# A change to a kernel

A Trainium2 kernel in Tile for eight cores. Each change is traced through the code before it is run; then its result is given, and at the end why.

## The inputs

From the reference program:

~~~python
D_MODEL = 1024
BATCH = 1
SEQ = 1024
DEPTH = 1
GRID_W = 64
CTX_LEN = 256
A_HEAD_DIM = 64
A_HEADS = D_MODEL // A_HEAD_DIM
A_WIDTH = A_HEADS * A_HEAD_DIM
A_DECAY_LORA = 64
A_ICLR_LORA = 64
A_CONV = 3
R_QK_DIM = 256
R_HEADS = D_MODEL // R_QK_DIM
R_V_DIM = 2 * R_QK_DIM
R_QK_WIDTH = R_HEADS * R_QK_DIM
R_V_WIDTH = R_HEADS * R_V_DIM
R_CHUNK = 128
ROPE_BASE = 10000.0
NORM_EPS = 1e-6
A_GN_EPS = 64e-5
R_GN_EPS = 1e-5
L2_EPS = 1e-12
IN_SIZES = (3 * A_WIDTH, A_WIDTH, 2 * A_DECAY_LORA, 2 * A_ICLR_LORA,
            R_QK_WIDTH, R_QK_WIDTH, R_V_WIDTH, R_V_WIDTH, D_MODEL, D_MODEL)
N_IN = sum(IN_SIZES)
kernel_name = 'hybrid_rwkv7_retention_prefix_block'
_first_inputs = setup_float32
_narrow_inputs = setup_float32
~~~

The reference program's inputs, by name, type and shape, before any split over the cores:

~~~text
x: bfloat16 [1, 1024, 1024]
c: bfloat16 [1, 1024]
ctx: bfloat16 [1, 256, 1024]
c_ctx: bfloat16 [1024]
norm_w: bfloat16 [1, 1024]
ada_w: bfloat16 [1, 1024, 3072]
ada_b: bfloat16 [1, 3072]
w_in: bfloat16 [1, 1024, 12544]
a_conv: bfloat16 [1, 3, 3072]
a_w_up: bfloat16 [1, 2, 64, 1024]
a_w0: bfloat16 [1, 2, 1024]
a_a_up: bfloat16 [1, 2, 64, 1024]
a_a0: bfloat16 [1, 2, 1024]
a_k_k: bfloat16 [1, 1024]
a_k_a: bfloat16 [1, 1024]
a_r_k: bfloat16 [1, 16, 64]
a_ln_w: bfloat16 [1, 1024]
a_ln_b: bfloat16 [1, 1024]
a_w_out: bfloat16 [1, 1024, 1024]
r_decay: bfloat16 [1, 2, 4]
r_ln_w: bfloat16 [1, 2048]
r_ln_b: bfloat16 [1, 2048]
r_w_out: bfloat16 [1, 2048, 1024]
w_out: bfloat16 [1, 1024, 1024]
final_norm_w: bfloat16 [1024]
~~~

## The kernel

This version passes the check below. Parts that the changes do not touch are left out, as marked.

~~~python
import numpy as np
import ml_dtypes
import concourse.bass as bass
import concourse.tile as tile
from concourse import mybir
F32 = mybir.dt.float32
BF = mybir.dt.bfloat16
I32 = mybir.dt.int32
A = mybir.ActivationFunctionType
O = mybir.AluOpType
GROUPS = [list(range(8))]
E05 = float(np.exp(-0.5))
NK = 8
FILL = {'pm': 3.0, 'prep': 4.0, 'gram': 3.0, 'bkt': 1.0, 'inv': 0.4, 'bon': 1.0, 'x': 1.0, 'mt': 1.0, 'chain': 0.6, 'out': 3, 'pz': 4}
def input_shard_spec():
    every = ("core_a", "core_b", "hbm")
    return {
        "x": (None, every, None),
        "ctx": (None, every, None),
        "ada_w": (None, None, every),
        "ada_b": (None, every),
    }
def _consts():
    p = np.arange(128)[:, None] % 64
    c = np.arange(64)[None, :]
    ms = [(p < c) * 1.0, (p <= c) * 1.0, (p < c) * -1.0, (p <= c) * -1.0,
          (p > c) * 1.0, (p >= c) * 1.0, (p > c) * -1.0, (p >= c) * -1.0]
    masks = np.stack(ms + [(p == c) * 1.0], 1)
    t = np.arange(1024)
    f = 10000.0 ** (-np.arange(64, dtype=np.float32) / np.float32(64))
    ang = np.concatenate([f[:, None] * (t // 64)[None], f[:, None] * (t % 64)[None]], 0)
    rope = np.stack([np.cos(ang), np.sin(ang)], 1)
    pp = np.arange(128)
    sq = np.zeros((128, 4, 128))
    sq[:, 0] = np.eye(128)
    sq[:, 1] = (pp[:, None] // 64) == (pp[None] // 64)
    sq[:, 2] = 1.0
    sq[:, 3] = sq[:, 0] - sq[:, 1] / 64
    b = lambda a: np.ascontiguousarray(a.astype(ml_dtypes.bfloat16))
    par = np.arange(8) % 2
    sc = np.stack([256.0 + 384 * par, 1024.0 - 384 * par, -512.0 * par], 1).astype(np.float32)
    return b(masks), b(rope), b(sq), np.ascontiguousarray(sc)
def kernel(tc, ins, outs):
    nc = tc.nc
    V, S, G, PE = nc.vector, nc.scalar, nc.gpsimd, nc.tensor
    pid = nc.partition_id()
    hid = pid // 2
    par = pid % 2
    masks_d, rope_d, sq_d, off_d = [nc.inline_tensor(a, name=n) for a, n in zip(_consts(), ("cmasks", "crope", "csq", "coff"))]
    import contextlib
    with contextlib.ExitStack() as es:
        sb = es.enter_context(tc.sbuf_pool(name="sb", bufs=1))
        psm = es.enter_context(tc.psum_pool(name="psm", bufs=3))
        psr = es.enter_context(tc.psum_pool(name="psr", bufs=5))
        es.enter_context(tc.manual_schedule(engines={mybir.EngineType.PE}))
        cnt = [0]
        def T(shape, dt=BF, name=None, tag=None, bufs=None, pool=None):
            cnt[0] += 1
            kw = {}
            if tag: kw["tag"] = tag
            if bufs: kw["bufs"] = bufs
            return (pool or sb).tile(shape, dt, name=f"{name or tag}_{cnt[0]}", **kw)
        def H(i, shape=(128, 1280), dt=BF):
            return T(list(shape), dt, tag=f"h{i}")
        def Fs(i, shape=(128, 1280)):
            return T(list(shape), F32, tag=f"f{i}")
        def MM():
            return T([128, 512], F32, tag="mm", pool=psm)
        def RW(dt=F32):
            return T([128, 512] if dt == F32 else [128, 1024], dt, tag="rw", pool=psr)
        def bc(ap, shape):
            return ap.to_broadcast(shape)
        mhalf = T([128, 1], F32, name="mhalf")
        G.memset(mhalf[:], -0.5)
        def rsqrt(src, n, scale, eps):
            y = T([128, n], F32, tag=f"ny{n}", bufs=2)
            if n <= 4:
                V.tensor_scalar(out=y[:], in0=src, scalar1=scale, scalar2=eps, op0=O.mult, op1=O.add)
                G.tensor_tensor(out=y[:], in0=y[:], in1=bc(mhalf[:], [128, n]), op=O.pow)
                return y
            x = T([128, n], F32, tag=f"nx{n}", bufs=2)
            t = T([128, n], F32, tag=f"nt{n}", bufs=2)
            V.tensor_scalar(out=x[:], in0=src, scalar1=scale, scalar2=eps, op0=O.mult, op1=O.add)
            V.tensor_scalar(out=y[:].bitcast(I32), in0=x[:].bitcast(I32), scalar1=-0.5, scalar2=float(0x5F3759DF), op0=O.mult, op1=O.add)
            for _ in range(2):
# ... lines 86 to 88 left out
            return y
        def gather(pieces, stream=None):
            with tc.collective(replica_groups=GROUPS, shared_outs=[o for o, _ in pieces], sems=len(pieces), stream=stream) as cc:
                incs = [cc.remote_dma_broadcast_einops(o, i, remote_sem=sm, repeat="R p f -> S p R f") for (o, i), sm in zip(pieces, cc.sems)]
                for (o, _), sm, inc in zip(pieces, cc.sems, incs):
                    cc.wait_inc(sm, inc, acquire=[o])
        def alltoall(out, in_, stream=None):
            with tc.collective(replica_groups=GROUPS, shared_outs=[out], sems=1, stream=stream) as cc:
                (recv,) = cc.sems
                inc = cc.remote_dma_broadcast_einops(out, in_, remote_sem=recv, rearrange="R p S f -> S p R f")
                cc.wait_inc(recv, inc, acquire=[out])
        with tc.manual_schedule(engines={mybir.EngineType.DVE, mybir.EngineType.Activation, mybir.EngineType.Pool, mybir.EngineType.SP}):
# ... lines 101 to 121 left out
            def wtile(tag, n):
                return T([128, n * NK], tag=tag)
            def wload(t, o, parts, hold=None):
                n = sum(w for _, w in parts)
                v = t[:, NK * o:NK * (o + n)].rearrange("p (k n) -> p k n", k=NK)
                o = 0
                if hold is not None:
                    st = min(w for _, w in parts)
                    S.copy(out=v[0:1, 0, 0:n:st], in_=bc(hold, [1, n // st]))
                for off, w in parts:
                    dst = v[:, :, o:o + w]
                    nc.sync.dma_start(out=dst, in_=win[:, :, bass.ds(off, w)] if not isinstance(off, int) else win[:, :, off:off + w])
                    o += w
                return v
# ... lines 136 to 178 left out
            def xtr(hf):
                px, pc = RW(), RW()
                for k in range(4):
                    kk_ = 4 * hf + k
                    PE.matmul(px[:, 128 * k:128 * k + 128], lhsT=xt[:, 128 * kk_:128 * kk_ + 128], rhs=dgx[:, 0:128], start=True, stop=True)
                for k in range(4):
                    kk_ = 4 * hf + k
                    PE.matmul(pc[:, 32 * k:32 * k + 32], lhsT=ct[:, 128 * kk_:128 * kk_ + 128], rhs=dgx[0:32, 128:160], start=True, stop=True)
                S.copy(out=snd[:, 4 * hf:4 * hf + 4, 128:160], in_=pc[:, 0:128].rearrange("p (k t) -> p k t", k=4))
                V.tensor_copy(out=snd[:, 4 * hf:4 * hf + 4, 0:128], in_=px[:, 0:512].rearrange("p (k t) -> p k t", k=4))
            xtr(0)
            vps = RW(BF)
            PE.transpose(vps[:, 0:11], rowsM[:], ident[0:11, 0:11])
            V.tensor_copy(out=vE[:, 16:27], in_=vps[:, 0:11])
            pa = RW()
            for b in range(3):
                for k in range(NK):
                    PE.matmul(pa[:, 2 * b:2 * b + 2], lhsT=adw[:, k, 128 * b:128 * b + 128], rhs=sc[:, :, k], start=k == 0, stop=k == NK - 1)
            mo = T([128, 6], F32, name="mo")
            for b in range(3):
# ... lines 199 to 208 left out
            S.activation(lg[:, 0:2], dec[:], A.Exp)
            V.tensor_scalar(out=lg[:, 2:4], in0=lg[:, 0:2], scalar1=-1.0, scalar2=None, op0=O.mult)
            V.tensor_tensor(out=lg[:, 4:6], in0=lg[:, 2:4], in1=offs[:, 0:2], op=O.mult)
            vf = t12[:, 0:1408]
            tg = t12[:, 1408:2816]
            V.tensor_scalar(out=vf, in0=vi, scalar1=offs[:, 2:3], scalar2=None, op0=O.add)
            V.tensor_scalar(out=tg, in0=vf, scalar1=lg[:, 2:3], scalar2=None, op0=O.mult)
            S.copy(out=w10[0:1, 1024:1025], in_=xall[0:1, 0, 0, 0:1])
            wl = wload(w10, 128, [(4096, 256)])
            wr = wload(w10, 512, [(pid * 128, 128)])
            wv = wload(w10, 384, [(pid * 128 + 2048, 128)])
            nc.sync.dma_start(out=wup[:], in_=ins["a_w_up"][0].rearrange("d k c -> (d k) c")[:, mine])
            nc.sync.dma_start(out=aup[:], in_=ins["a_a_up"][0].rearrange("d k c -> (d k) c")[:, mine])
            masks = T([128, 9, 64], name="masks")
            nc.sync.dma_start(out=masks[:], in_=masks_d[:, :, :])
            w11 = wtile("W11", 640)
            wm = wload(w11, 384, [(pid * 128 + 10496, 128), (pid * 128 + 11520, 128)])
            mod = modall[:].rearrange("p r (j c) -> p (r j) c", j=3)
            s1 = T([128, 8, 2], F32, name="s1")
            V.scalar_tensor_tensor(out=s1[:], in0=mod[:, 8:16, :], scalar=1.0, in1=bc(vE[:, 19:27].unsqueeze(2), [128, 8, 2]), op0=O.add, op1=O.mult)
            sh = T([128, 8, 2], F32, name="sh")
            V.tensor_copy(out=sh[:], in_=mod[:, 0:8, :])
            gt = T([128, 8], F32, name="gt")
            V.tensor_scalar(out=gt[:], in0=mod[:, 16:24, 0], scalar1=0.25, scalar2=None, op0=O.mult)
            uT = T([128, NK, 1280], tag="U20")
            def modulate(ks):
                for k in ks:
                    for (o0, on, c0, cn_, b) in ((0, 1024, 0, 128, 0), (1024, 256, 128, 32, 1)):
                        dst = uT[:, k, o0:o0 + on].rearrange("p (r t) -> p r t", r=8)
                        src = xall[:, k // 4, :, 160 * (k % 4) + c0:160 * (k % 4) + c0 + cn_]
                        if k in (2, 6):
                            S.activation(dst, src, A.Identity, scale=s1[:, k, b:b + 1], bias=sh[:, k, b:b + 1])
                        else:
                            V.tensor_scalar(out=dst, in0=src, scalar1=s1[:, k, b:b + 1], scalar2=sh[:, k, b:b + 1], op0=O.mult, op1=O.add)
            modulate((0, 1, 2, 3))
            V.scalar_tensor_tensor(out=tg, in0=vf, scalar=lg[:, 1:2], in1=tg, op0=O.mult, op1=O.min)
# ... lines 245 to 251 left out
        vec = T([128, 50], F32, name="vec")
        col = lambda i, n=1: vec[:, i:i + n]
        XR = [(0, 512), (512, 512)]
        ALLR = XR + [(1024, 256)]
        def projg(lhs, ranges, cb):
            for t0, tn in ranges:
                ps = MM()
                for k in range(NK):
                    PE.matmul(ps[:, 0:tn], lhsT=lhs(k), rhs=uT[:, k, t0:t0 + tn], start=k == 0, stop=k == NK - 1)
                    if k % 2 and k < NK - 1:
                        yield tn / 512 * 0.54
                cb(ps[:, 0:tn], t0, tn)
                yield tn / 512 * 0.54
        def proj(lhs, ranges, cb):
            pss = [MM() for _ in ranges]
            for kh in range(2):
                for (t0, tn), ps in zip(ranges, pss):
                    for k in range(4 * kh, 4 * kh + 4):
                        PE.matmul(ps[:, 0:tn], lhsT=lhs(k), rhs=uT[:, k, t0:t0 + tn], start=k == 0, stop=k == NK - 1)
            for (t0, tn), ps in zip(ranges, pss):
                cb(ps[:, 0:tn], t0, tn)
# ... lines 273 to 276 left out
        def need(flag):
            while flag not in done:
                yield -1
        def pause(n):
            for _ in range(n):
                yield -1
        def filler():
            def gate(wt, c0, dst):
                def cb(ps, t0, tn):
                    th = T([128, 512], tag="gth", bufs=2)
                    S.activation(th[:], ps, A.Tanh, scale=0.5)
                    V.scalar_tensor_tensor(out=dst(t0), in0=th[:].rearrange("p (s t) -> p s t", t=128), scalar=1.0,
                                           in1=ps.rearrange("p (s t) -> p s t", t=128), op0=O.add, op1=O.mult)
                yield from projg(lambda k: wt[:, k, c0:c0 + 128], XR, cb)
# ... lines 291 to 347 left out
            ST = u2[:, 0:5]
# ... lines 349 to 446 left out
        flr = filler()
        def fill(us):
            while us > 0.2:
                c = next(flr, None)
                if c is None or c < 0:
                    return
                us -= c
        def cproj(pre, wt, with_ctx=True):
            for a, b in ((0, 1), (257, 258), (1282, 1284)):
                G.memset(pre[:, a:b], 0.0)
            proj(lambda k: wt[:, k, :], ALLR if with_ctx else XR, lambda ps, t0, tn: S.copy(out=pre[:, pad(t0):pad(t0) + tn], in_=ps))
        def taps(pre, y, q, with_ctx=True):
            for o0, i0, n in ([(0, 0, 256)] if with_ctx else []) + [(256, 257, 1024)]:
                dst = y[:, o0:o0 + n]
                V.tensor_scalar(out=dst, in0=pre[:, i0:i0 + n], scalar1=col(q), scalar2=None, op0=O.mult)
                for j in (1, 2):
                    V.scalar_tensor_tensor(out=dst, in0=pre[:, i0 + j:i0 + j + n], scalar=col(3 * j + q), in1=dst, op0=O.mult, op1=O.add)
# ... lines 464 to 470 left out
        V.tensor_copy(out=vec[:], in_=lps[:, 0:50])
        hv = T([128, 8], F32, name="hv")
        V.tensor_scalar(out=hv[:, 0:4], in0=col(9, 4), scalar1=0.5, scalar2=None, op0=O.mult)
        V.tensor_scalar(out=hv[:, 4:5], in0=col(14), scalar1=0.5, scalar2=None, op0=O.mult)
        V.tensor_scalar(out=hv[:, 5:6], in0=col(14), scalar1=-0.5, scalar2=1.0, op0=O.mult, op1=O.add)
        kc = H(0)
        taps(kpre, kc, 1)
        sq = H(9)
# ... lines 479 to 486 left out
        S.copy(out=los[:, 1, :], in_=pl[:, 160:320])
        hold = los[0:1, 1, 0:1]
        S.copy(out=w11[0:1, 0:2049:2048], in_=bc(hold, [1, 2]))
# ... lines 490 to 505 left out
        def spread(rs, n, dst):
            V.tensor_copy(out=dst[:].rearrange("p (c t) -> p c t", t=64), in_=bc(rs[:].unsqueeze(2), [128, n, 64]))
# ... lines 508 to 512 left out
        for c0, n in ((0, 4), (4, 4), (8, 2)):
# ... lines 514 to 518 left out
        SS, TA = [None] * 2, [None] * 2
        ch = lambda ap: ap.rearrange("p (c t) -> p c t", t=64)
        KB = T([128, 8, 1280], tag="KB")
        KR, BK, PC, kds, PP = [], [], [], [], []
        def prep_mm(d):
# ... lines 524 to 541 left out
            P = H(9 if d == 0 else 13, [128, 20, 66])
# ... lines 543 to 555 left out
        def prep_el(d):
# ... lines 557 to 564 left out
            if d == 0:
                taps(rpre, rc, 0, False)
            V.tensor_tensor(out=ch(kr[:, 1, :])[:, 4:20, :], in0=ch(rc[:])[:, 4:20, :], in1=P[:, 4:20, p0:p0 + 64], op=O.mult)
            V.tensor_tensor(out=bk[:, 1, :], in0=kd[:], in1=Pi[:], op=O.mult)
            KR.append(kr), BK.append(bk)
        prep_mm(0)
        fill(FILL["pm"])
        prep_mm(1)
        fill(FILL["pm"])
        prep_el(0)
        fill(FILL["prep"])
        vt = T([128, 10, 128], name="vt")
        def transp(src, dst, eng, neg=False):
            for g0 in (0, 5):
                ps = RW(BF)
                for i in range(5):
                    PE.transpose(ps[:, 128 * i:128 * i + 128], src(g0 + i), ident)
                v = ps[:, 0:640].rearrange("p (c n) -> p c n", n=128)
                if neg:
                    S.mul(out=dst(g0), in_=v, mul=-1.0)
                elif eng is V:
                    V.tensor_copy(out=dst(g0), in_=v)
                else:
                    S.copy(out=dst(g0), in_=v)
        Z, nB, Kt, X, E_, Mt, Nn, hist = [], [], [], [], [], [], [], []
        def bk_transp(d):
            b_, k_ = H(d, [128, 10, 128]), H(8 + d, [128, 10, 128])
            transp(lambda c: BK[d][:, 0, 128 * c:128 * c + 128], lambda g0: b_[:, g0:g0 + 5, :], S, neg=True)
            transp(lambda c: BK[d][:, 1, 128 * c:128 * c + 128], lambda g0: k_[:, g0:g0 + 5, :], S)
            nB.append(b_), Kt.append(k_)
        groups = [((d, h), [(d, h, cp) for cp in range(2, 10)]) for d in range(2) for h in range(2)]
        groups.insert(2, ("c", [(d, h, cp) for h in range(2) for d in range(2) for cp in range(2)]))
        J64 = [slice(0, 64), slice(64, 128)]
        NR, AK, MC = {}, {}, {}
        inv = T([128, 10240], tag="A20")
        akt = T([128, 4608], tag="W10")
        io, ao = [0], [0]
        def cut(t, o, n, **kw):
            a = t[:, o[0]:o[0] + n]
            o[0] += n
            return a
        def evac_mask(dst, src, mi, n, w):
            V.tensor_tensor(out=dst, in0=src, in1=bc(masks[:, mi:mi + w, :].unsqueeze(1), [128, n, w, 64]), op=O.mult)
        vc = H(2)
        for gi, (key, slots) in enumerate(groups):
            if gi == 1:
                prep_el(1)
            if gi == 2:
                taps(vpre, vc, 2)
                done.add("prep")
            w = 1 if key == "c" else 2
            NR[key] = cut(inv, io, 512 * (w + 1)).rearrange("p (s a t) -> p s a t", a=w + 1, t=64)
            AK[key] = cut(akt, ao, 512 * w).rearrange("p (s a t) -> p s a t", a=w, t=64)
            MC[key] = cut(inv, io, 512).rearrange("p (s t) -> p s t", t=64)
            for q in (0, 4):
                for kind, dst in ((0, NR[key]), (1, AK[key])):
                    ps = RW()
                    pv = ps[:, 0:256 * w].rearrange("p (s a t) -> p s a t", a=w, t=64)
                    for si in range(4):
                        d, h, cp = slots[q + si]
                        for j in range(2):
                            tk = slice(64 * (2 * cp + j), 64 * (2 * cp + j) + 64)
                            PE.matmul(pv[J64[j], si, :, :], lhsT=BK[d][J64[h], kind, tk], rhs=KR[d][J64[h], 0:w, tk], start=True, stop=True)
                    if kind == 1 and key != "c":
                        S.copy(out=dst[:, q:q + 4], in_=pv)
                        if q:
                            G.tensor_tensor(out=dst, in0=dst, in1=bc(masks[:, 4 * key[0]:4 * key[0] + 2, :].unsqueeze(1), [128, 8, 2, 64]), op=O.mult)
                        continue
                    if kind == 0 and key != "c":
                        V.tensor_tensor(out=dst[:, q:q + 4, 0, :], in0=pv[:, :, 0, :], in1=bc(masks[:, 4 * key[0] + 2:4 * key[0] + 3, :], [128, 4, 64]), op=O.mult)
                        S.copy(out=dst[:, q:q + 4, 2, :], in_=pv[:, :, 1, :])
                        if q:
                            G.tensor_tensor(out=dst[:, :, 2, :], in0=dst[:, :, 2, :], in1=bc(masks[:, 4 * key[0] + 3:4 * key[0] + 4, :], [128, 8, 64]), op=O.mult)
                        continue
                    for si in ((0, 2) if key == "c" else (0,)):
                        n = 2 if key == "c" else 4
                        d = slots[q + si][0]
                        mi = 4 * d + (2 if kind == 0 else 0)
                        o = dst[:, q + si:q + si + n]
                        if kind == 0:
                            o = o[:, :, 0:1] if w == 1 else o[:, :, 0:3:2]
                        evac_mask(o, pv[:, si:si + n], mi, n, w)
            for q0, qn in (((0, 4), (4, 4)) if key == "c" else ((0, 8),)):
                ps = RW()
                pv = ps[:, 0:64 * qn].rearrange("p (s t) -> p s t", t=64)
                for si in range(qn):
                    d, h, cp = slots[q0 + si]
                    for j in range(2):
                        tk = slice(64 * (2 * cp + j), 64 * (2 * cp + j) + 64)
                        PE.matmul(pv[J64[j], si, :], lhsT=KR[d][J64[h], 0, tk], rhs=BK[d][J64[h], 0, tk], start=True, stop=True)
                for si in ((0, 2) if key == "c" else (0,)):
                    n = 2 if key == "c" else 8
                    mi = 6 if slots[q0 + si][0] == 0 else 2
                    V.tensor_tensor(out=MC[key][:, q0 + si:q0 + si + n, :], in0=pv[:, si:si + n, :], in1=bc(masks[:, mi:mi + 1, :], [128, n, 64]), op=O.mult)
            V.tensor_tensor(out=NR[key][:, :, 1, :], in0=NR[key][:, :, 0, :], in1=bc(masks[:, 8:9, :], [128, 8, 64]), op=O.add)
            fill(FILL["gram"])
            if key in ((0, 1), (1, 1)):
                bk_transp(key[0])
                fill(FILL["bkt"])
        transp(lambda c: vc[:, 128 * c:128 * c + 128], lambda g0: vt[:, g0:g0 + 5, :], S)
        ci = 0
        for lvl in range(6):
            last = lvl == 5
            for key, slots in groups:
                nt, m = NR[key], MC[key]
                lo, hi = (0, 1) if lvl == 0 else (1, 2) if lvl >= 4 else (0, 2)
                pq = []
                for q in (0, 4):
                    ps = RW()
                    pv = ps[:].rearrange("p (s a t) -> p s a t", a=2, t=64)
                    for si in range(4):
                        for j in range(2):
                            PE.matmul(pv[J64[j], si, lo:hi, :], lhsT=m[J64[j], q + si, :], rhs=nt[J64[j], q + si, lo:hi, :], start=True, stop=True)
                    pq.append(pv)
                if not last:
                    pm = RW()
                    for si in range(8):
                        for j in range(2):
                            PE.matmul(pm[J64[j], 64 * si:64 * si + 64], lhsT=nt[J64[j], si, 0, :], rhs=m[J64[j], si, :], start=True, stop=True)
                for q, pv in zip((0, 4), pq):
                    if lvl:
                        V.tensor_tensor(out=nt[:, q:q + 4, 1, :], in0=pv[:, :, 1, :], in1=nt[:, q:q + 4, 1, :], op=O.add)
                    if lvl < 4:
                        S.copy(out=nt[:, q:q + 4, 0, :], in_=pv[:, :, 0, :])
                if not last:
                    if ci % 5 < 2:
                        V.tensor_copy(out=m[:], in_=pm[:].rearrange("p (s t) -> p s t", t=64))
                    else:
                        S.copy(out=m[:], in_=pm[:].rearrange("p (s t) -> p s t", t=64))
                ci += 1
                fill(FILL["inv"])
        bon = H(6, [128, 1024])
        bonv = H(7, [128, 1024])
        G.tensor_tensor(out=bon[:], in0=kds[0][:, 256:1280], in1=kds[1][:, 256:1280], op=O.add)
        V.scalar_tensor_tensor(out=bon[:], in0=rc[:, 256:1280], scalar=col(15), in1=bon[:], op0=O.mult, op1=O.mult)
        fill(FILL["bon"])
        for t0, tn in XR:
            ps = RW()
            PE.matmul(ps[:], lhsT=bd1, rhs=bon[:, t0:t0 + tn], start=True, stop=True)
            V.tensor_tensor(out=bonv[:, t0:t0 + tn], in0=ps[:], in1=vc[:, 256 + t0:256 + t0 + tn], op=O.mult)
        while "gates" not in done:
            fill(0.5)
        gAf = sh_["gA"][:].rearrange("p s t -> p (s t)")
        G.tensor_scalar(out=bonv[:], in0=bonv[:], scalar1=col(17), scalar2=None, op0=O.add)
        G.tensor_tensor(out=bonv[:], in0=bonv[:], in1=gAf, op=O.mult)
        G.tensor_scalar(out=gAf, in0=gAf, scalar1=col(16), scalar2=None, op0=O.mult)
        zt = T([128, 5120], tag="W11")
        for d in range(2):
            z = zt[:, 2560 * d:2560 * d + 2560].rearrange("p (c h a t) -> p c h a t", c=10, h=2, a=2)
            for g0 in (0, 5):
                ps = RW(BF)
                for i in range(5):
                    PE.transpose(ps[:, 128 * i:128 * i + 128], KR[d][:, 0, 128 * (g0 + i):128 * (g0 + i) + 128], ident)
                V.tensor_copy(out=z[:, g0:g0 + 5, :, 0, :], in_=ps[:, 0:640].rearrange("p (c h n) -> p c h n", h=2, n=64))
            Z.append(z)
            X.append(z)
            E_.append(H(10 + d, [128, 8, 2, 64]))
            Mt.append(H(12 + d, [128, 10, 2, 64]))
            Nn.append(Fs(d, [128, 10, 2, 64]))
            hist.append(H(2 + d, [128, 20, 64]))
        for key, slots in groups:
            ps = RW()
            for si, (d, h, cp) in enumerate(slots):
                for j in range(2):
                    PE.matmul(ps[J64[j], 64 * si:64 * si + 64], lhsT=AK[key][J64[j], si, 0, :], rhs=vt[J64[j], cp, 64 * h:64 * h + 64], start=True, stop=True)
            if key == "c":
                v = ps[:].rearrange("p (h d c t) -> p d c h t", h=2, d=2, c=2)
                for d in range(2):
                    for h in range(2):
                        S.copy(out=Z[d][:, 0:2, h, 1, :], in_=v[:, d, :, h, :])
            else:
                d, h = key
                S.copy(out=Z[d][:, 2:10, h, 1, :], in_=ps[:].rearrange("p (c t) -> p c t", t=64))
            fill(FILL['x'])
            for q in (0, 4):
                ps = RW()
                pv = ps[:].rearrange("p (s a t) -> p s a t", a=2, t=64)
                for si in range(4):
                    d, h, cp = slots[q + si]
                    for j in range(2):
                        PE.matmul(pv[J64[j], si, :, :], lhsT=NR[key][J64[j], q + si, 1, :], rhs=Z[d][J64[j], cp, h, :, :], start=True, stop=True)
                if key == "c":
                    for si in (0, 2):
                        d, h, cp = slots[q + si]
                        V.tensor_copy(out=X[d][:, 0:2, h], in_=pv[:, si:si + 2])
                else:
                    d, h = key
                    S.copy(out=X[d][:, 2 + q:6 + q, h], in_=pv)
        fill(FILL['x'])
        for d in range(2):
            for c0, n in ((0, 2), (2, 8)):
                for j in range(2):
                    pcv = PC[d][:].rearrange("p (c j) -> p c j", j=2)[:, c0:c0 + n, j:j + 1]
                    ps = RW()
                    for i in range(n):
                        cp = c0 + i
                        for h in range(2):
                            PE.matmul(ps[J64[h], 64 * i:64 * i + 64], lhsT=X[d][J64[j], cp, h, 0, :], rhs=nB[d][J64[j], cp, 64 * h:64 * h + 64], start=True, stop=True)
                    S.copy(out=Mt[d][:, c0:c0 + n, j, :], in_=ps[:, 0:64 * n].rearrange("p (c t) -> p c t", t=64))
                    fill(FILL['mt'])
                    ps = RW()
                    for i in range(n):
                        cp = c0 + i
                        for h in range(2):
                            PE.matmul(ps[J64[h], 64 * i:64 * i + 64], lhsT=Kt[d][J64[j], cp, 64 * h:64 * h + 64], rhs=vt[J64[j], cp, 64 * h:64 * h + 64], start=True, stop=False)
                            PE.matmul(ps[J64[h], 64 * i:64 * i + 64], lhsT=nB[d][J64[j], cp, 64 * h:64 * h + 64], rhs=X[d][J64[j], cp, h, 1, :], start=False, stop=True)
                    V.tensor_tensor(out=Nn[d][:, c0:c0 + n, j, :], in0=ps[:, 0:64 * n].rearrange("p (c t) -> p c t", t=64), in1=bc(pcv, [128, n, 64]), op=O.mult)
                    if c0 == 2:
                        ps = RW()
                        for i in range(n):
                            for h in range(2):
                                PE.matmul(ps[J64[h], 64 * i:64 * i + 64], lhsT=X[d][J64[j], c0 + i, h, 0, :], rhs=NR[(d, h)][J64[j], i, 2, :], start=True, stop=True)
                        V.tensor_tensor(out=E_[d][:, :, j, :], in0=ps[:].rearrange("p (c t) -> p c t", t=64),
                                        in1=KR[d][:, 1, 256:1280].rearrange("p (c j t) -> p c j t", j=2, t=64)[:, :, j, :], op=O.add)
        ov = Fs(2, [128, 8, 2, 64])
        for j in range(2):
            ps = RW()
            for i in range(8):
                cp = i + 2
                for h in range(2):
                    for d in range(2):
                        PE.matmul(ps[J64[h], 64 * i:64 * i + 64], lhsT=vt[J64[j], cp, 64 * h:64 * h + 64], rhs=AK[(d, h)][J64[j], i, 1, :], start=d == 0, stop=False)
                        PE.matmul(ps[J64[h], 64 * i:64 * i + 64], lhsT=X[d][J64[j], cp, h, 1, :], rhs=NR[(d, h)][J64[j], i, 2, :], start=False, stop=d == 1)
            S.copy(out=ov[:, :, j, :], in_=ps[:].rearrange("p (c t) -> p c t", t=64))
        done.add("ov")
        order = [list(range(20)), [3, 2, 1, 0] + list(range(19, 3, -1))]
        for i in range(19):
            if i:
                fill(FILL['chain'])
            for d in range(2):
                c, nx = order[d][i], order[d][i + 1]
                if i == 0:
                    V.tensor_copy(out=hist[d][:, nx, :], in_=Nn[d][:, c // 2, c % 2, :])
                    continue
                ps = RW()
                for h in range(2):
                    PE.matmul(ps[J64[h], 0:64], lhsT=masks[J64[h], 8, :], rhs=hist[d][J64[h], c, :], start=True, stop=False)
                for h in range(2):
                    PE.matmul(ps[J64[h], 0:64], lhsT=Mt[d][J64[h], c // 2, c % 2, :], rhs=hist[d][J64[h], c, :], start=False, stop=True)
                V.scalar_tensor_tensor(out=hist[d][:, nx, :], in0=ps[:, 0:64], scalar=PC[d][:, c:c + 1], in1=Nn[d][:, c // 2, c % 2, :], op0=O.mult, op1=O.add)
        po = [RW() for j in range(2)]
        for j in range(2):
            for i in range(8):
                for d in range(2):
                    for h in range(2):
                        PE.matmul(po[j][J64[h], 64 * i:64 * i + 64], lhsT=hist[d][J64[h], 2 * i + 4 + j, :], rhs=E_[d][J64[h], i, j, :], start=d == 0, stop=d == 1)
        ob = H(4, [128, 8, 2, 64])
        for j in range(2):
# ... lines 813 to 817 left out
        dds = []
        for hf, (t0, tn) in enumerate(XR):
            ps = RW()
            PE.matmul(ps[:], lhsT=cen, rhs=obf[:, t0:t0 + tn], start=True, stop=True)
            S.activation(d2[:, t0:t0 + tn], ps[:], A.Square)
            dds.append(ps)
        fill(FILL['out'])
        pn = RW()
        for c in range(8):
            PE.matmul(pn[:, 2 * c:2 * c + 2], lhsT=d2[:, 128 * c:128 * c + 128], rhs=sel2, start=True, stop=True)
# ... lines 828 to 868 left out
        V.tensor_tensor(out=fsum[:], in0=fs[:, 0:1], in1=fs[:, 1:2], op=O.add)
# ... lines 870 to 880 left out
~~~

## The check

Each version is built for the chip and then run in the instruction-level simulator with its race detector on. The run must end, and the outputs must be finite and agree with the reference within bounds. A version can fail by a data race, a semaphore race, a deadlock, NaN or inf, wrong values, a read of memory that it has not written, or a refusal by the build. The simulator fills memory that was never written with NaN and refuses most reads of bytes that still belong to an earlier tile. Tile gives a tile its slot at its first write; tiles of one tag take their slots in the order in which the code first writes them, while other ready work may be reordered; a deadlock over slots is found when the kernel is built.

## Change 1, to the kernel above

~~~diff
--- before.py
+++ after.py
@@ -11,7 +11,7 @@
 GROUPS = [list(range(8))]
 E05 = float(np.exp(-0.5))
 NK = 8
-FILL = {'pm': 3.0, 'prep': 4.0, 'gram': 3.0, 'bkt': 1.0, 'inv': 0.4, 'bon': 1.0, 'x': 1.0, 'mt': 1.0, 'chain': 0.6, 'out': 3, 'pz': 4}
+FILL = {'pm': 3.0, 'prep': 4.0, 'gram': 3.0, 'bkt': 1.0, 'inv': 0.4, 'bon': 1.0, 'x': 1.0, 'x2': 0.5, 'mt': 1.0, 'chain': 0.6, 'out': 3, 'pz': 4}
 def input_shard_spec():
     every = ("core_a", "core_b", "hbm")
     return {
@@ -39,14 +39,16 @@
     b = lambda a: np.ascontiguousarray(a.astype(ml_dtypes.bfloat16))
     par = np.arange(8) % 2
     sc = np.stack([256.0 + 384 * par, 1024.0 - 384 * par, -512.0 * par], 1).astype(np.float32)
-    return b(masks), b(rope), b(sq), np.ascontiguousarray(sc)
+    h32, p32, c32 = (np.arange(128)[:, None] // 32) % 2, np.arange(128)[:, None] % 32, np.arange(32)[None, :]
+    m32 = np.stack([(h32 == 0) * -1.0 + 0 * c32, (p32 < c32) * -1.0, (h32 == 1) * -1.0 + 0 * c32, (p32 > c32) * -1.0, (p32 == c32) * 1.0], 1)
+    return b(masks), b(rope), b(sq), b(m32), np.ascontiguousarray(sc)
 def kernel(tc, ins, outs):
     nc = tc.nc
     V, S, G, PE = nc.vector, nc.scalar, nc.gpsimd, nc.tensor
     pid = nc.partition_id()
     hid = pid // 2
     par = pid % 2
-    masks_d, rope_d, sq_d, off_d = [nc.inline_tensor(a, name=n) for a, n in zip(_consts(), ("cmasks", "crope", "csq", "coff"))]
+    masks_d, rope_d, sq_d, m32_d, off_d = [nc.inline_tensor(a, name=n) for a, n in zip(_consts(), ("cmasks", "crope", "csq", "cm32", "coff"))]
     import contextlib
     with contextlib.ExitStack() as es:
         sb = es.enter_context(tc.sbuf_pool(name="sb", bufs=1))
@@ -221,6 +223,8 @@
             nc.sync.dma_start(out=aup[:], in_=ins["a_a_up"][0].rearrange("d k c -> (d k) c")[:, mine])
             masks = T([128, 9, 64], name="masks")
             nc.sync.dma_start(out=masks[:], in_=masks_d[:, :, :])
+            m32 = T([128, 5, 32], name="m32")
+            nc.sync.dma_start(out=m32[:], in_=m32_d[:, :, :])
             w11 = wtile("W11", 640)
             wm = wload(w11, 384, [(pid * 128 + 10496, 128), (pid * 128 + 11520, 128)])
             mod = modall[:].rearrange("p r (j c) -> p (r j) c", j=3)
@@ -595,16 +599,28 @@
         groups = [((d, h), [(d, h, cp) for cp in range(2, 10)]) for d in range(2) for h in range(2)]
         groups.insert(2, ("c", [(d, h, cp) for h in range(2) for d in range(2) for cp in range(2)]))
         J64 = [slice(0, 64), slice(64, 128)]
-        NR, AK, MC = {}, {}, {}
+        B32 = [[slice(64 * j + 32 * b, 64 * j + 32 * b + 32) for b in range(2)] for j in range(2)]
+        NS, AK, MC, RM, VM = {}, {}, {}, {}, {}
         inv = T([128, 10240], tag="A20")
         akt = T([128, 4608], tag="W10")
         io, ao = [0], [0]
-        def cut(t, o, n, **kw):
+        def cut(t, o, n):
             a = t[:, o[0]:o[0] + n]
             o[0] += n
             return a
-        def evac_mask(dst, src, mi, n, w):
-            V.tensor_tensor(out=dst, in0=src, in1=bc(masks[:, mi:mi + w, :].unsqueeze(1), [128, n, w, 64]), op=O.mult)
+        def swapped(ap, b):
+            v = ap.rearrange("p (a t) -> p a t", a=2)
+            return v if b else v[:, ::-1, :]
+        def evac32(key, dst, pv, flip):
+            if key == "c":
+                dv = dst.rearrange("p (h d c) a t -> p d h c (a t)", h=2, d=2)
+                sv = pv.rearrange("p (h d c) a t -> p d h c (a t)", h=2, d=2)
+                for d in range(2):
+                    m = m32[:, 2 * (d ^ flip):2 * (d ^ flip) + 2, :].rearrange("p a t -> p (a t)").unsqueeze(1).unsqueeze(1)
+                    V.tensor_tensor(out=dv[:, d], in0=sv[:, d], in1=bc(m, [128, 2, 2, 64]), op=O.mult)
+            else:
+                d = key[0] ^ flip
+                V.tensor_tensor(out=dst, in0=pv, in1=bc(m32[:, 2 * d:2 * d + 2, :].unsqueeze(1), [128, 8, 2, 32]), op=O.mult)
         vc = H(2)
         for gi, (key, slots) in enumerate(groups):
             if gi == 1:
@@ -613,86 +629,88 @@
                 taps(vpre, vc, 2)
                 done.add("prep")
             w = 1 if key == "c" else 2
-            NR[key] = cut(inv, io, 512 * (w + 1)).rearrange("p (s a t) -> p s a t", a=w + 1, t=64)
+            NS[key] = cut(inv, io, 768).rearrange("p (s a t) -> p s a t", a=3, t=32)
+            MC[key] = cut(inv, io, 512).rearrange("p (s a t) -> p s a t", a=2, t=32)
+            VM[key] = cut(inv, io, 256).rearrange("p (s t) -> p s t", t=32)
             AK[key] = cut(akt, ao, 512 * w).rearrange("p (s a t) -> p s a t", a=w, t=64)
-            MC[key] = cut(inv, io, 512).rearrange("p (s t) -> p s t", t=64)
+            tk = lambda cp, j, b=None: slice(64 * (2 * cp + j), 64 * (2 * cp + j) + 64) if b is None else slice(64 * (2 * cp + j) + 32 * b, 64 * (2 * cp + j) + 32 * b + 32)
+            for flip, dst in ((0, NS[key][:, :, 0:2, :]), (1, MC[key])):
+                ps = RW()
+                pv = ps[:].rearrange("p (s a t) -> p s a t", a=2, t=32)
+                for si, (d, h, cp) in enumerate(slots):
+                    l, r = (BK[d][J64[h], 0], KR[d][J64[h], 0]) if flip == 0 else (KR[d][J64[h], 0], BK[d][J64[h], 0])
+                    for j in range(2):
+                        for b in range(2):
+                            PE.matmul(pv[B32[j][b], si, :, :], lhsT=l[:, tk(cp, j, b)], rhs=swapped(r[:, tk(cp, j)], b), start=True, stop=True)
+                evac32(key, dst, pv, flip)
+            V.tensor_tensor(out=NS[key][:, :, 2, :], in0=NS[key][:, :, 1, :], in1=bc(m32[:, 4:5, :], [128, 8, 32]), op=O.add)
+            fill(FILL["gram"] / 2)
             for q in (0, 4):
-                for kind, dst in ((0, NR[key]), (1, AK[key])):
-                    ps = RW()
-                    pv = ps[:, 0:256 * w].rearrange("p (s a t) -> p s a t", a=w, t=64)
-                    for si in range(4):
-                        d, h, cp = slots[q + si]
-                        for j in range(2):
-                            tk = slice(64 * (2 * cp + j), 64 * (2 * cp + j) + 64)
-                            PE.matmul(pv[J64[j], si, :, :], lhsT=BK[d][J64[h], kind, tk], rhs=KR[d][J64[h], 0:w, tk], start=True, stop=True)
-                    if kind == 1 and key != "c":
-                        S.copy(out=dst[:, q:q + 4], in_=pv)
-                        if q:
-                            G.tensor_tensor(out=dst, in0=dst, in1=bc(masks[:, 4 * key[0]:4 * key[0] + 2, :].unsqueeze(1), [128, 8, 2, 64]), op=O.mult)
-                        continue
-                    if kind == 0 and key != "c":
-                        V.tensor_tensor(out=dst[:, q:q + 4, 0, :], in0=pv[:, :, 0, :], in1=bc(masks[:, 4 * key[0] + 2:4 * key[0] + 3, :], [128, 4, 64]), op=O.mult)
-                        S.copy(out=dst[:, q:q + 4, 2, :], in_=pv[:, :, 1, :])
-                        if q:
-                            G.tensor_tensor(out=dst[:, :, 2, :], in0=dst[:, :, 2, :], in1=bc(masks[:, 4 * key[0] + 3:4 * key[0] + 4, :], [128, 8, 64]), op=O.mult)
-                        continue
-                    for si in ((0, 2) if key == "c" else (0,)):
-                        n = 2 if key == "c" else 4
+                ps = RW()
+                pv = ps[:, 0:256 * w].rearrange("p (s a t) -> p s a t", a=w, t=64)
+                for si in range(4):
+                    d, h, cp = slots[q + si]
+                    for j in range(2):
+                        PE.matmul(pv[J64[j], si, :, :], lhsT=BK[d][J64[h], 1, tk(cp, j)], rhs=KR[d][J64[h], 0:w, tk(cp, j)], start=True, stop=True)
+                if key == "c":
+                    for si in (0, 2):
                         d = slots[q + si][0]
-                        mi = 4 * d + (2 if kind == 0 else 0)
-                        o = dst[:, q + si:q + si + n]
-                        if kind == 0:
-                            o = o[:, :, 0:1] if w == 1 else o[:, :, 0:3:2]
-                        evac_mask(o, pv[:, si:si + n], mi, n, w)
-            for q0, qn in (((0, 4), (4, 4)) if key == "c" else ((0, 8),)):
+                        V.tensor_tensor(out=AK[key][:, q + si:q + si + 2], in0=pv[:, si:si + 2], in1=bc(masks[:, 4 * d:4 * d + 1, :].unsqueeze(1), [128, 2, 1, 64]), op=O.mult)
+                else:
+                    S.copy(out=AK[key][:, q:q + 4], in_=pv)
+            if w == 2:
+                G.tensor_tensor(out=AK[key], in0=AK[key], in1=bc(masks[:, 4 * key[0]:4 * key[0] + 2, :].unsqueeze(1), [128, 8, 2, 64]), op=O.mult)
+                RM[key] = cut(inv, io, 512).rearrange("p (s t) -> p s t", t=64)
                 ps = RW()
-                pv = ps[:, 0:64 * qn].rearrange("p (s t) -> p s t", t=64)
-                for si in range(qn):
-                    d, h, cp = slots[q0 + si]
+                for si, (d, h, cp) in enumerate(slots):
                     for j in range(2):
-                        tk = slice(64 * (2 * cp + j), 64 * (2 * cp + j) + 64)
-                        PE.matmul(pv[J64[j], si, :], lhsT=KR[d][J64[h], 0, tk], rhs=BK[d][J64[h], 0, tk], start=True, stop=True)
-                for si in ((0, 2) if key == "c" else (0,)):
-                    n = 2 if key == "c" else 8
-                    mi = 6 if slots[q0 + si][0] == 0 else 2
-                    V.tensor_tensor(out=MC[key][:, q0 + si:q0 + si + n, :], in0=pv[:, si:si + n, :], in1=bc(masks[:, mi:mi + 1, :], [128, n, 64]), op=O.mult)
-            V.tensor_tensor(out=NR[key][:, :, 1, :], in0=NR[key][:, :, 0, :], in1=bc(masks[:, 8:9, :], [128, 8, 64]), op=O.add)
-            fill(FILL["gram"])
+                        PE.matmul(ps[J64[j], 64 * si:64 * si + 64], lhsT=BK[d][J64[h], 0, tk(cp, j)], rhs=KR[d][J64[h], 1, tk(cp, j)], start=True, stop=True)
+                S.copy(out=RM[key], in_=ps[:].rearrange("p (s t) -> p s t", t=64))
+                G.tensor_tensor(out=RM[key], in0=RM[key], in1=bc(masks[:, 4 * key[0] + 3:4 * key[0] + 4, :], [128, 8, 64]), op=O.mult)
+            fill(FILL["gram"] / 2)
             if key in ((0, 1), (1, 1)):
                 bk_transp(key[0])
                 fill(FILL["bkt"])
         transp(lambda c: vc[:, 128 * c:128 * c + 128], lambda g0: vt[:, g0:g0 + 5, :], S)
+        BLK = [(j, b) for j in range(2) for b in range(2)]
         ci = 0
-        for lvl in range(6):
-            last = lvl == 5
+        for lvl in range(5):
             for key, slots in groups:
-                nt, m = NR[key], MC[key]
-                lo, hi = (0, 1) if lvl == 0 else (1, 2) if lvl >= 4 else (0, 2)
-                pq = []
-                for q in (0, 4):
-                    ps = RW()
-                    pv = ps[:].rearrange("p (s a t) -> p s a t", a=2, t=64)
-                    for si in range(4):
-                        for j in range(2):
-                            PE.matmul(pv[J64[j], si, lo:hi, :], lhsT=m[J64[j], q + si, :], rhs=nt[J64[j], q + si, lo:hi, :], start=True, stop=True)
-                    pq.append(pv)
-                if not last:
+                ns, m = NS[key], MC[key][:, :, 1, :]
+                lo, hi = (0, 1) if lvl == 0 else (1, 2) if lvl >= 3 else (0, 2)
+                ps = RW()
+                pv = ps[:].rearrange("p (s a t) -> p s a t", a=2, t=32)
+                for si in range(8):
+                    for j, b in BLK:
+                        r = B32[j][b]
+                        PE.matmul(pv[r, si, lo:hi, :], lhsT=m[r, si, :], rhs=ns[r, si, 1 + lo:1 + hi, :], start=True, stop=True, tile_position=(r.start, r.start))
+                if lvl < 4:
                     pm = RW()
+                    pmv = pm[:, 0:256].rearrange("p (s t) -> p s t", t=32)
                     for si in range(8):
-                        for j in range(2):
-                            PE.matmul(pm[J64[j], 64 * si:64 * si + 64], lhsT=nt[J64[j], si, 0, :], rhs=m[J64[j], si, :], start=True, stop=True)
-                for q, pv in zip((0, 4), pq):
-                    if lvl:
-                        V.tensor_tensor(out=nt[:, q:q + 4, 1, :], in0=pv[:, :, 1, :], in1=nt[:, q:q + 4, 1, :], op=O.add)
-                    if lvl < 4:
-                        S.copy(out=nt[:, q:q + 4, 0, :], in_=pv[:, :, 0, :])
-                if not last:
-                    if ci % 5 < 2:
-                        V.tensor_copy(out=m[:], in_=pm[:].rearrange("p (s t) -> p s t", t=64))
+                        for j, b in BLK:
+                            r = B32[j][b]
+                            PE.matmul(pmv[r, si, :], lhsT=ns[r, si, 1, :], rhs=m[r, si, :], start=True, stop=True, tile_position=(r.start, r.start))
+                if lvl:
+                    V.tensor_tensor(out=ns[:, :, 2, :], in0=pv[:, :, 1, :], in1=ns[:, :, 2, :], op=O.add)
+                if lvl < 3:
+                    S.copy(out=ns[:, :, 1, :], in_=pv[:, :, 0, :])
+                if lvl < 4:
+                    if ci % 3 == 0:
+                        V.tensor_copy(out=m, in_=pmv)
                     else:
-                        S.copy(out=m[:], in_=pm[:].rearrange("p (s t) -> p s t", t=64))
+                        S.copy(out=m, in_=pmv)
                 ci += 1
                 fill(FILL["inv"])
+        for key, slots in groups:
+            ps = RW()
+            pv = ps[:, 0:256].rearrange("p (s t) -> p s t", t=32)
+            for si in range(8):
+                for j, b in BLK:
+                    r, o = B32[j][1 - b], B32[j][b]
+                    PE.matmul(pv[o, si, :], lhsT=MC[key][r, si, 0, :], rhs=NS[key][r, si, 2, :], start=True, stop=True, tile_position=(r.start, o.start))
+            S.copy(out=VM[key], in_=pv)
+            fill(FILL["inv"])
         bon = H(6, [128, 1024])
         bonv = H(7, [128, 1024])
         G.tensor_tensor(out=bon[:], in0=kds[0][:, 256:1280], in1=kds[1][:, 256:1280], op=O.add)
@@ -741,8 +759,9 @@
                 pv = ps[:].rearrange("p (s a t) -> p s a t", a=2, t=64)
                 for si in range(4):
                     d, h, cp = slots[q + si]
-                    for j in range(2):
-                        PE.matmul(pv[J64[j], si, :, :], lhsT=NR[key][J64[j], q + si, 1, :], rhs=Z[d][J64[j], cp, h, :, :], start=True, stop=True)
+                    for j, b in BLK:
+                        r = B32[j][b]
+                        PE.matmul(pv[r, si, :, :], lhsT=NS[key][r, q + si, 2, :], rhs=Z[d][r, cp, h, :, :], start=True, stop=True, tile_position=(r.start, r.start))
                 if key == "c":
                     for si in (0, 2):
                         d, h, cp = slots[q + si]
@@ -750,6 +769,24 @@
                 else:
                     d, h = key
                     S.copy(out=X[d][:, 2 + q:6 + q, h], in_=pv)
+        fill(FILL['x'])
+        for key, slots in groups:
+            for q in (0, 4):
+                ps = RW()
+                pv = ps[:].rearrange("p (s a t) -> p s a t", a=2, t=64)
+                for si in range(4):
+                    d, h, cp = slots[q + si]
+                    for j, b in BLK:
+                        r, o = B32[j][b], B32[j][1 - b]
+                        PE.matmul(pv[o, si, :, :], lhsT=VM[key][r, q + si, :], rhs=X[d][r, cp, h, :, :], start=True, stop=True, tile_position=(r.start, o.start))
+                if key == "c":
+                    for si in (0, 2):
+                        d, h, cp = slots[q + si]
+                        V.tensor_tensor(out=X[d][:, 0:2, h], in0=pv[:, si:si + 2], in1=X[d][:, 0:2, h], op=O.add)
+                else:
+                    d, h = key
+                    V.tensor_tensor(out=X[d][:, 2 + q:6 + q, h], in0=pv, in1=X[d][:, 2 + q:6 + q, h], op=O.add)
+            fill(FILL['x2'])
         fill(FILL['x'])
         for d in range(2):
             for c0, n in ((0, 2), (2, 8)):
@@ -773,7 +810,7 @@
                         ps = RW()
                         for i in range(n):
                             for h in range(2):
-                                PE.matmul(ps[J64[h], 64 * i:64 * i + 64], lhsT=X[d][J64[j], c0 + i, h, 0, :], rhs=NR[(d, h)][J64[j], i, 2, :], start=True, stop=True)
+                                PE.matmul(ps[J64[h], 64 * i:64 * i + 64], lhsT=X[d][J64[j], c0 + i, h, 0, :], rhs=RM[(d, h)][J64[j], i, :], start=True, stop=True)
                         V.tensor_tensor(out=E_[d][:, :, j, :], in0=ps[:].rearrange("p (c t) -> p c t", t=64),
                                         in1=KR[d][:, 1, 256:1280].rearrange("p (c j t) -> p c j t", j=2, t=64)[:, :, j, :], op=O.add)
         ov = Fs(2, [128, 8, 2, 64])
@@ -784,7 +821,7 @@
                 for h in range(2):
                     for d in range(2):
                         PE.matmul(ps[J64[h], 64 * i:64 * i + 64], lhsT=vt[J64[j], cp, 64 * h:64 * h + 64], rhs=AK[(d, h)][J64[j], i, 1, :], start=d == 0, stop=False)
-                        PE.matmul(ps[J64[h], 64 * i:64 * i + 64], lhsT=X[d][J64[j], cp, h, 1, :], rhs=NR[(d, h)][J64[j], i, 2, :], start=False, stop=d == 1)
+                        PE.matmul(ps[J64[h], 64 * i:64 * i + 64], lhsT=X[d][J64[j], cp, h, 1, :], rhs=RM[(d, h)][J64[j], i, :], start=False, stop=d == 1)
             S.copy(out=ov[:, :, j, :], in_=ps[:].rearrange("p (c t) -> p c t", t=64))
         done.add("ov")
         order = [list(range(20)), [3, 2, 1, 0] + list(range(19, 3, -1))]
~~~

### Trace

1. The hunks, in order.
 - `FILL` gains `'x2'`.
 - `_consts` builds `m32`, [128,5,32], and returns it fourth of five; `kernel` unpacks five names.
 - New SBUF tile `m32`, 320 bytes per partition, loaded by a sync DMA.
 - `NR` is replaced by `NS`, `VM`, `RM`, with new cuts of `inv` (tag A20); helpers `B32`, `swapped`, `evac32`.
 - Gram: 32-row outputs, all eight slots of a group in one `RW()` bank for each `flip`.
 - Inversion: five levels on 32x32 blocks with `tile_position`, then a `VM` pass.
 - `X` pass by 32-blocks, then a second pass that adds `VM` times `X` into `X`.
 - Readers of `NR[...][..., 2, :]` move to `RM`.

2. Constants. The return order `masks, rope, sq, m32, sc` matches the names `"cm32", "coff"`. `m32` is written by the DMA from `m32_d[:, :, :]` before any use. All five entries stack to [128,5,32], since `+ 0 * c32` widens the two block masks. Growth is small. Closed.

3. Does `inv` overflow? Each group cuts 768 + 512 + 256 = 1536, five groups take 7680, and four `RM` cuts add 2048. The total is 9728 of 10240. `akt` takes 4*1024 + 512 = 4608, exactly its width. Fits.

4. Shapes of the gram. For `flip` 0, `pv[B32[j][b], si, :, :]` is [32,2,32]; lhsT is 64 rows by 32 columns; `swapped(...)` is [64,2,32]. For b=0 the halves are reversed, so a=0 is the off-diagonal block and a=1 the diagonal one; for b=1 natural order gives the same. With d=0, mask 0 keeps off-diagonal rows of block 0 and mask 1 is strictly upper, as in the old `p < c`; with `flip` the masks exchange. In `evac32` for "c", (a t) merges since strides are 32 and 1, and slots are ordered (h d c), matching `groups.insert`. Each V instruction has one PSUM input. Closed.

5. Which row tiles write each gram bank? The row tile comes from where the operands start, `J64[h]`; the column tile from the output, `B32[j][b]`. For key (0,0) every slot has h=0: one row tile, rows 0-63. Key (0,1) has only rows 64-127. These are consistent.
 For key "c" the slots are `for h in range(2) for d in range(2) for cp in range(2)`: si 0-3 have h=0, si 4-7 have h=1. The new loop `for si, (d, h, cp) in enumerate(slots)` writes all eight into one `ps = RW()`, a single 2 KiB bank.
 First trip, si=0, j=0, b=0: rows 0-63 into partitions 0-31, bytes 0-255. Last h=0 trip, si=3, j=1, b=1: rows 0-63 into partitions 96-127. Next, si=4, j=0, b=0: rows 64-127 into partitions 0-31 of the same bank, bytes 1024-1279. Last, si=7: rows 64-127 into partitions 96-127, bytes 1792-2047. Thus all four quadrants of this bank are written by both row tiles, on both flips.

6. Does anything order those writes? All are PE matmuls issued back to back, with no other engine's result between si=3 and si=4. `evac32` comes after all 32 matmuls. The Trainium skill's PSUM page says that different row tiles cannot access one PSUM bank at once, that software must synchronise them, and that such writes into one bank x quadrant raise the collision error or give wrong sums at small widths. Disjoint columns do not help, as the conflict is by bank and quadrant. Program order on PE gives no wait between them: the TensorE page has matmuls on different row groups overlapping in the array. The scheduler's same-bank handling gives two TensorE instructions queue order only, which is not enough across row tiles. The suspicion stands.

7. Did the old code have the same pattern? Its gram loops took a fresh `RW()` for each `q` in (0, 4), so "c" had h=0 in one bank and h=1 in the other. The old `MC` loop used `((0, 4), (4, 4)) if key == "c"`, again one h per bank. The split goes away with the removed lines. New `AK` still opens `RW()` per q, so it keeps one h per bank.

8. Diagonal levels. `pv[r, si, lo:hi, :]` with lhsT at `r` maps row tile r to quadrant r only, so no quadrant sees two row tiles. Level 0 gives N²; level 1 gives N⁴ and applies N²; level 2 gives N⁸ and applies N⁴; level 3 applies N⁸ and forms the transposed N¹⁶; level 4 applies it. Strict 32x32 triangles need no more. `ns` slots 1 and 2 and `m` are written in the gram before their first read.

9. `VM` and the second pass. Row tile r goes to the other 32-block o of its 64-half, one to one, so each quadrant again has one row tile. `MC[..., 0]` at r, transposed, is the N block [o,r]; times the diagonal inverse at r it gives `VM` at rows o. Then `VM` at r, transposed, times `X` at r adds into the other block. This is the block-triangular inverse, values as expected. `X` is `Z` (`X.append(z)`), and its in-place add follows the matmuls that read it.

10. `RM` is cut only for w==2 and read only under keys (d, h); `S.copy` writes it before the Pool multiply, SBUF only. Slots: at most two `RW` banks are held at once in the level loop, fewer than before. Whether the builder accepts a 64-row, 32-column tile at output partition 96 without `tile_position`, the Trainium skill does not say beyond allowing starts at 0/32/64/96. The omitted parts of `prep_mm`, `prep_el` and `rsqrt` do not bear on this.

11. Forecast. The block algebra, space and slots appear sound. The fault met first is the "c" gram: one bank, every quadrant, written by rows 0-63 and then rows 64-127 without a wait, on both flips. It lies in the program itself on every schedule, and the expected report is a PSUM bank conflict between matmuls, a data race. A build refusal of the new tile shapes is a lesser possibility.

Verdict before the run: it fails with a data race (chance of passing: 12 in 100).

### Result

The version failed with a data race.

~~~text
concourse.bass_interp.WorkerRaceCondition: Worker process crashed during simulation: 1 (exit code 1), 2 (exit code 1), 3 (exit code 1), 4 (exit code 1), 5 (exit code 1), 6 (exit code 1), 7 (exit code 1), 8 (exit code 1)
Worker 1 raised bass_rust.PsumBankConflict: PSUM bank conflict (core 0): PE WRITE(rw_141_946) and the earlier PE WRITE(rw_141_946) both use PSUM bank 7, partitions 0-31, and nothing orders them: the earlier instruction is PE instruction #928 and engine PE is only synchronized with PE instructions through #842. PSUM collision: two Tensor Engine matmuls from different row tiles (stationary operands at SBUF partitions 0 and 64, tiling mode 64x32) write the same PSUM bank quadrant (partitions 0-31 and 0-31) without ordering. The PE array runs different row tiles of one tiling mode concurrently; on [cut]
Prior Instruction I-959 :  PE Matmult out=[dt.float32@rw_141_946_set+192:[[512, 32], [1, 64]]] in=[dt.bfloat16@KB_78_510_set+5280:[[10240, 64], [-32, 2], [1, 32]], dt.bfloat16@KB_78_510_set+7808:[[10240, 64], [1, 32]]] start_tensor_calc=True stop_tensor_calc=True tile_size=(64, 32) tile_position=(0, 0) ldweights=False  layer=timed_kernel
Current Instruction I-963 :  PE Matmult out=[dt.float32@rw_141_946_set+256:[[512, 32], [1, 64]]] in=[dt.bfloat16@KB_78_510_set+655392:[[10240, 64], [-32, 2], [1, 32]], dt.bfloat16@KB_78_510_set+657920:[[10240, 64], [1, 32]]] start_tensor_calc=True stop_tensor_calc=True tile_size=(64, 32) tile_position=(64, 0) ldweights=False  layer=timed_kernel
Prior Instruction Traceback:
File "kernel.py", line 644, in kernel
PE.matmul(pv[B32[j][b], si, :, :], lhsT=l[:, tk(cp, j, b)], rhs=swapped(r[:, tk(cp, j)], b), start=True, stop=True)
~~~

## Trying a fix

Steps 5 and 6 found it: I-959 writes slot 3 (+192) from row tile 0, I-963 slot 4 (+256) from row tile 64, both into bank 7, partitions 0-31. Prior #928 lies past #842. Each h of "c" needs its own bank, for both flips; the tail is cut.

~~~diff
--- before.py
+++ after.py
@@ -614,9 +614,7 @@
         def evac32(key, dst, pv, flip):
             if key == "c":
-                dv = dst.rearrange("p (h d c) a t -> p d h c (a t)", h=2, d=2)
-                sv = pv.rearrange("p (h d c) a t -> p d h c (a t)", h=2, d=2)
                 for d in range(2):
-                    m = m32[:, 2 * (d ^ flip):2 * (d ^ flip) + 2, :].rearrange("p a t -> p (a t)").unsqueeze(1).unsqueeze(1)
-                    V.tensor_tensor(out=dv[:, d], in0=sv[:, d], in1=bc(m, [128, 2, 2, 64]), op=O.mult)
+                    m = m32[:, 2 * (d ^ flip):2 * (d ^ flip) + 2, :].unsqueeze(1)
+                    V.tensor_tensor(out=dst[:, 2 * d:2 * d + 2], in0=pv[:, 2 * d:2 * d + 2], in1=bc(m, [128, 2, 2, 32]), op=O.mult)
             else:
                 d = key[0] ^ flip
@@ -636,12 +634,13 @@
             tk = lambda cp, j, b=None: slice(64 * (2 * cp + j), 64 * (2 * cp + j) + 64) if b is None else slice(64 * (2 * cp + j) + 32 * b, 64 * (2 * cp + j) + 32 * b + 32)
             for flip, dst in ((0, NS[key][:, :, 0:2, :]), (1, MC[key])):
-                ps = RW()
-                pv = ps[:].rearrange("p (s a t) -> p s a t", a=2, t=32)
-                for si, (d, h, cp) in enumerate(slots):
-                    l, r = (BK[d][J64[h], 0], KR[d][J64[h], 0]) if flip == 0 else (KR[d][J64[h], 0], BK[d][J64[h], 0])
-                    for j in range(2):
-                        for b in range(2):
-                            PE.matmul(pv[B32[j][b], si, :, :], lhsT=l[:, tk(cp, j, b)], rhs=swapped(r[:, tk(cp, j)], b), start=True, stop=True)
-                evac32(key, dst, pv, flip)
+                for q, qn in (((0, 4), (4, 4)) if key == "c" else ((0, 8),)):
+                    ps = RW()
+                    pv = ps[:, 0:64 * qn].rearrange("p (s a t) -> p s a t", a=2, t=32)
+                    for si, (d, h, cp) in enumerate(slots[q:q + qn]):
+                        l, r = (BK[d][J64[h], 0], KR[d][J64[h], 0]) if flip == 0 else (KR[d][J64[h], 0], BK[d][J64[h], 0])
+                        for j in range(2):
+                            for b in range(2):
+                                PE.matmul(pv[B32[j][b], si, :, :], lhsT=l[:, tk(cp, j, b)], rhs=swapped(r[:, tk(cp, j)], b), start=True, stop=True)
+                    evac32(key, dst[:, q:q + qn], pv, flip)
             V.tensor_tensor(out=NS[key][:, :, 2, :], in0=NS[key][:, :, 1, :], in1=bc(m32[:, 4:5, :], [128, 8, 32]), op=O.add)
             fill(FILL["gram"] / 2)
~~~

Each "c" gram bank now receives one h, hence one row tile, and each half is masked before its slot returns. Two more RW tiles are used in turn, held one at a time among five slots; SBUF is unchanged. The inversion, VM and X passes keep one row tile per quadrant. Untested until now are those passes and the changed fill points, whose filler is partly left out. The algebra checks, so a pass is likelier than not. Chance of passing: 77 in 100.

The patched version passed the check.

The run confirms that one bank for each h of "c" removes the conflict, and that the inversion, `VM` and `X` passes keep within bounds; the patched version was not run on a chip. The patch cures the fault without an added wait: the two halves write different banks. It gives up the single bank for the eight "c" slots per `flip`. The edit to `evac32` was not tested alone. No other printed loop needs it.

## Why change 1 failed

The Trainium skill's PSUM page gives the rule: matmuls from different row tiles of one tiling mode may not write one bank and quadrant unsynchronised. Queue order is no such wait: the message says that nothing orders the two writes. Before the change, a fresh `RW()` for each half of "c" kept the row tiles in separate banks. A chip would be harmed: the page measured error 1004 at 4 or more fp32 columns per matmul; these have 64.

The trace in hindsight. The forecast was right, and steps 5 and 6 decided it. Recounted: the A20 cuts are 5*1536 + 4*512 = 9728, `akt` is 4608, and byte 1024 is fp32 column 256 of the bank. Step 7's account of the old split also holds. Step 10's doubt about 64-row, 32-column tiles without `tile_position` is settled for the build, which chose that tile size. Steps 8 and 9, on the block algebra, were not reached by the failing run; the patched version leaves those lines alone and passed.

To carry over. When a change merges matmul groups into one PSUM bank, list for each bank and quadrant the start partitions of the operands that write it: two different row tiles of one tiling mode there need separate banks, or a wait or an explicit drain, however disjoint their columns.
